# A change to a kernel

A Trainium2 kernel in raw Bass. Each change is traced through the code before it is run; then its result is given, and at the end why.

## The inputs

From the reference program:

~~~python
D_MODEL = 1024
BATCH = 1
SEQ = 256
DEPTH = 1
CTX_LEN = 256
GRID_W = 64
HEAD_DIM = 64
GQA_HEADS = 8
GQA_KV_HEADS = 2
GQA_GROUP = GQA_HEADS // GQA_KV_HEADS
DIFF_HEADS = 4
DIFF_V_DIM = 2 * HEAD_DIM
MIX_WIDTH = GQA_HEADS * HEAD_DIM + DIFF_HEADS * DIFF_V_DIM
A_Q_COLS = GQA_HEADS * HEAD_DIM
A_KV_COLS = GQA_KV_HEADS * HEAD_DIM
B_QK_COLS = DIFF_HEADS * 2 * HEAD_DIM
B_V_COLS = DIFF_HEADS * DIFF_V_DIM
QKV_COLS = A_Q_COLS + 2 * A_KV_COLS + 2 * B_QK_COLS + B_V_COLS
Q_BLOCK = 128
ROPE_THETA = 10000.0
N_EXPERTS = 32
TOP_K = 4
D_FF = D_MODEL
SWIGLU_ALPHA = 1.702
SWIGLU_LIMIT = 7.0
EXPERT_BLOCK = 128
N_MOD = 6
EPS = 1e-6
DEPTH_2 = 2
N_MIXERS = 2
N_RET = (DEPTH_2 + 1) // 2
N_S5 = DEPTH_2 // 2
RET_HEADS = 4
RET_DK = D_MODEL // RET_HEADS
RET_DV = 2 * RET_DK
RET_QK = RET_HEADS * RET_DK
RET_V = RET_HEADS * RET_DV
RET_PROJ = 2 * RET_QK + 2 * RET_V
RET_CHUNK = 128
ROPE_BASE = 10000.0
S5_GROUP = 16
S5_GROUPS = D_MODEL // S5_GROUP
S5_STATE = 64
def setup_inputs(seed=0):
    out = dict(first_inputs(seed))
    for name, value in second_inputs(seed + 1).items():
        if name != "x":
            out[name + "_2"] = value
    return out
def setup_inputs(seed=0):
    import zlib
    import numpy as np
    out = dict(_drawn_inputs(seed))
    spreads = {}
    factors = {'g_attn': 3.538,
     'gqa_q_norm': 8.0,
     'gqa_k_norm': 8.0,
     'b_router': 3.978,
     'b_in': 8.0,
     'b_out': 8.0,
     's5_lam_re_2': 64.0,
     's5_log_dt_2': 16.211,
     's5_b_re_2': 25.743,
     's5_b_im_2': 24.979,
     's5_c_re_2': 23.706,
     's5_c_im_2': 28.024,
     'ffn_conv_b_2': 5.172,
     'final_norm_g_2': 7.944,
     'diff_subln': 3.825,
     's5_lam_im_2': 5.839}
    for name, (base, spread) in spreads.items():
        noise = np.random.default_rng([zlib.crc32(name.encode()), seed]).standard_normal(out[name].shape)
        drawn = base * np.exp(spread * noise) if base else spread * noise
        out[name] = __import__('jax').numpy.asarray(drawn.astype(out[name].dtype))
    for name, factor in factors.items():
        out[name] = (out[name] * factor).astype(out[name].dtype)
    return out
~~~

## The kernel

This version passes the check below. Parts that the changes do not touch are left out, as marked.

~~~python
from contextlib import ExitStack
import numpy as np
import concourse.bass as bass
from concourse import mybir
F32 = mybir.dt.float32
I32 = mybir.dt.int32
U32 = mybir.dt.uint32
ALU = mybir.AluOpType
ACT = mybir.ActivationFunctionType
AX_X = mybir.AxisListType.X
P = 128
T = 256
TT = T // P
# ... lines 14 to 23 left out
E = 32
# ... lines 25 to 38 left out
ALPHA = 1.702
# ... lines 40 to 44 left out
KF = FF // P
# ... lines 46 to 62 left out
BANK = 512
# ... lines 64 to 140 left out
PRODUCTS = {1: ("A11", "B11"), 2: ("A12", "B21"), 3: ("S4", "B22"), 4: ("A22", "T4"), 5: ("S1", "T1"),
            6: ("S2", "T2"), 7: ("S3", "T3")}
# ... lines 143 to 147 left out
SEVEN_UP = (1,)
SEVEN_DOWN = (1,)
GATE_PAIRS = {layer: [0] + [m for s in range(6, 11) for m in (2 * s - 10, 2 * s - 11)] for layer in SEVEN_UP}
# ... lines 151 to 174 left out
def plan():
# ... lines 176 to 179 left out
        turn.update(among=banks, next=0)
# ... lines 181 to 199 left out
        for key in keys:
            slabs[key] = turn["chunks"]
    chunk(("norm", 1))
    for key in MOD_KEYS[:4]:
# ... lines 204 to 208 left out
    for key in SUMMED[:2]:
        slab(key, 0)
    slab("qb", 2)
    for key in SUMMED[2:4]:
        slab(key, 0)
    slab("kb", 4)
    for key in SUMMED[4:SUMMED_1]:
# ... lines 216 to 225 left out
        for key in ATT_SLABS[t]:
# ... lines 227 to 234 left out
    for key in GAP_KEYS[:2]:
# ... lines 236 to 238 left out
    for key in GAP_KEYS[2:]:
# ... lines 240 to 246 left out
    for key in MOD_KEYS[24:26]:
# ... lines 248 to 255 left out
        for key in SUMMED[SUMMED_1 + 2 * s:SUMMED_1 + 2 * s + 2]:
# ... lines 257 to 264 left out
    def ffn(layer):
# ... lines 266 to 278 left out
        for s in range(0, 8, 2):
            if layer in SEVEN_DOWN:
                seven([("down", layer, s), ("down", layer, s + 1)], SEVEN if s else TOGETHER)
                if s == 0:
                    take_turns(4, 5, 6, 7)
            else:
                slab(("down", layer, s), 1)
                slab(("down", layer, s + 1), 1)
# ... lines 287 to 321 left out
    for key in SLAB_KEYS[SLABS_1:]:
# ... lines 323 to 334 left out
    def __init__(self, eng, sem, base=0):
        self.eng, self.sem, self.base, self.n = eng, sem, base, 0
    def mark(self, ins):
        ins.then_inc(self.sem, 1)
        self.n += 1
    def link(self, ins):
        self.mark(ins)
        self.eng.wait_ge(self.sem, self.base + self.n)
def transformer_blocks_kernel(nc, small, const, xT, cT, pos, w_ada, w_qkv, w_o, w_router, w_in,
# ... lines 344 to 346 left out
    with ctx:
        def sb(name, shape, dt=F32):
            return ctx.enter_context(nc.sbuf_tensor(name, shape, dt))
        def sem(name):
            return ctx.enter_context(nc.semaphore(name))
# ... lines 352 to 365 left out
        psum = ctx.enter_context(nc.psum_tensor("psum", [P, 8, BANK], F32))
# ... lines 367 to 432 left out
        gate = cut(TT, E)
# ... lines 434 to 472 left out
        val = cut(KF, T)
        after_val = cut.at
        conv = after_decay[:, 0:4 * T].rearrange("p (a b) -> p a b", b=2 * T)
        conv_t = after_decay[:, 4 * T:8 * T].rearrange("p (a b) -> p a b", b=2 * T)
# ... lines 477 to 498 left out
        s5_g = flat(ring[:, HELD[0]:HELD[0] + 2, :]).rearrange("p (u c n) -> p u c n", u=S5_PAIRS, c=2)
        s5_c_pow = flat(ring[:, HELD[2]:HELD[2] + 2, :]).rearrange("p (u c n) -> p u c n", u=S5_PAIRS, c=2)
        at = CONST["rope_perm"][0]
        assert CONST["fold"][0] - at >= 1024
        spare = consts[:, at:at + 1024]
        c_t = [spare[:, 512 * n:512 * n + 512].rearrange("p (a b) -> p a b", b=GROUP) for n in range(2)]
        b_block = after_decay.rearrange("p (c u n) -> p c u n", c=2, n=32)
        tab_t, tab_u = spare[:, 0:BANK], spare[:, BANK:2 * BANK]
        in_frame = spare.rearrange("p (c u t) -> p c u t", c=2, t=S5_CHUNKS)
        scanned = after_decay[:, 0:1024].rearrange("p (c u t) -> p c u t", c=2, t=S5_CHUNKS)
        states = [state_0, state_1]
# ... lines 510 to 517 stand in the diff
        down_sums = [sum_room[:, 2 * SLAB - 3 * KF // 2 * P:], sum_room[:, 0:down_set]]
        gates_at = [conv.rearrange("p a (m t) -> p (a m) t", t=T), rstd]
        up_tokens = flat(sq[:]).rearrange("p (n k t) -> p n k t", n=4, t=P)
        down_tokens = arena[:, after_val:after_val + KF // 2 * 4 * P].rearrange("p (n k t) -> p n k t", n=4, t=P)
        first_product, with_sixth, with_seventh, with_fifth = (spare[:, T * n:T * n + T] for n in range(4))
        assert after_val + KF // 2 * 4 * P + up_set <= ARENA
        def up_weights(layer, s):
            w = slab(("up", layer, s))
            s3, s2, s4 = (up_sums[s % 2][:, D * n:D * n + D].rearrange("p (k m) -> p k m", m=T) for n in range(3))
            return {"A11": w[:, 0:4, 0:T], "A12": w[:, 4:8, 0:T], "A21": w[:, 0:4, T:BANK], "A22": w[:, 4:8, T:BANK],
                    "S1": w[:, 0:4, T:BANK], "S2": s2, "S3": s3, "S4": s4}
        def down_weights(layer, s):
            w = [slab(("down", layer, s + n)) for n in range(2)]
# ... lines 531 to 538 left out
        def down_blocks():
            b = {f"B{j + 1}{l + 1}": val[:, j:KF:2, P * l:P * l + P] for j in range(2) for l in range(2)}
            return b | {f"T{n + 1}": down_tokens[:, n] for n in range(4)}
        def up_out(s, i, l):
            m = 4 * s + 2 * i
            out = val[:, m:m + 2, :] if m < KF else gates_at[s % 2][:, 2 * i:2 * i + 2, :]
# ... lines 545 to 628 left out
        ret_sq = sem("ret_sq")
        ret_sq_paired = sem("retention_squares_added_in_pairs")
        ret_sq_summed = sem("retention_squares_added_over_tiles")
        ret_guess = sem("ret_guess")
        ret_done = sem("ret_done")
        rout_ready = sem("rout_ready")
        rout_added = sem("rout_added")
        val_ready = sem("val_ready")
        conv_start = sem("conv_start")
        conv_ready = sem("conv_ready")
        conv_tanh = sem("conv_tanh")
        act_ready = sem("act_ready")
        weights_summed = sem("weights_summed")
        tokens_summed = sem("tokens_summed")
        pair_copied = sem("finished_pairs_copied")
        first_copied = sem("first_product_copied_beside_the_second")
        down_added = sem("down_product_added_to_x")
        s5_dt = sem("s5_dt")
        s5_exp = sem("s5_exp")
        s5_angle = sem("s5_angle")
        s5_ab = sem("s5_ab")
        s5_b_turned = sem("s5_b_turned")
        s5_b_copied = sem("s5_b_copied")
        s5_b_powers = sem("s5_b_powers")
        s5_g_turned = sem("s5_g_turned")
        s5_g_copied = sem("s5_g_copied")
        s5_c_powers = sem("s5_c_powers")
        s5_zeroed = sem("s5_zeroed")
        s5_d_copied = sem("s5_d_copied")
# ... lines 658 to 676 left out
        class ExpertSems:
            def __init__(self):
# ... lines 679 to 691 left out
                self.act_ready = sem("expert_act_ready")
# ... lines 693 to 698 left out
        def source(key):
# ... lines 700 to 718 left out
            if kind == "down":
# ... lines 720 to 737 left out
        def two(ap):
            return ap.rearrange("p (a b) -> p a b", a=2)
# ... lines 740 to 750 left out
        def summed_tokens(kind, layer, n):
            before = sum(4 * (at in SEVEN_UP) + 6 * (at in SEVEN_DOWN) for at in range(layer))
            return before + n + (4 if kind == "down" else 0)
# ... lines 754 to 756 left out
        def slab_left(eng, key):
            if key in SUMMED:
                eng.wait_ge(mod_summed, SUMMED.index(key) + 1)
            elif key in MOD_NUMBER:
                eng.wait_ge(rows_used, MOD_NUMBER[key] + 1)
            elif key in EARLY_KEYS:
# ... lines 763 to 790 left out
        NORM_AFTER = {
            2: [[("wo0", 0)], [("wo0", 1)], [("wo1", 0)], [("wo1", 1)]],
            5: [[], [], [(("rout", 2), 0)], [(("rout", 3), 0)]],
            6: [[(("down", 0, 2 * s + a), 0) for a in range(2)] for s in range(4)],
# ... lines 795 to 798 left out
        def summed(i):
            return (0, 2, 5, 6, 7, 8).index(i) + 1
        def norm_turn(i):
            return NORM_ORDER.index(i)
# ... lines 803 to 809 left out
        block = ctx.enter_context(nc.Block())
        @block.sync
        def _(sp):
# ... lines 813 to 843 left out
            def pair_left(i, j):
                if j < 2:
                    sp.wait_ge(moe.product_ready, i * 6 - 2)
                elif j < 4:
                    sp.wait_ge(moe.rows_done, i * 4)
                elif j < 6:
# ... lines 850 to 884 left out
            def last_pair_left(j):
                if j < 2:
                    sp.wait_ge(moe.product_ready, 6 * PAIRS - 2)
                elif j < 4:
# ... lines 889 to 904 left out
            for n, key in enumerate(SLAB_KEYS[SLABS_1:]):
# ... lines 906 to 908 left out
                elif isinstance(FREED[key], int):
# ... lines 910 to 920 left out
        @block.tensor
        def _(pe):
# ... lines 923 to 1078 left out
            for t in range(KEY_TILES):
# ... lines 1080 to 1086 left out
                for i in ROPES_AFTER[t]:
# ... lines 1088 to 1090 left out
                    elif i < 4:
# ... lines 1092 to 1111 left out
            def turn(n, maps):
# ... lines 1113 to 1115 left out
                elif n == 1:
# ... lines 1117 to 1241 left out
            nc.tensor.matmul(b[:, 0:E], con("before"), mask[:, 0, :], start=True, stop=True)
            nc.tensor.matmul(b[:, E:2 * E], con("ones"), mask[:, 0, :], start=True, stop=False)
            nc.tensor.matmul(b[:, E:2 * E], con("before"), mask[:, 1, :], start=False, stop=True)
# ... lines 1245 to 1248 left out
            for t in range(TT):
                ins = nc.tensor.matmul(bank(("gates", 0))[0:E, t * P:t * P + P], gate[:, t, :],
# ... lines 1251 to 1275 left out
            def experts(s, halves, i, full, tile, first=False, wide=False, last_pair=False):
# ... lines 1277 to 1280 left out
                def rows(j, act, k_tiles, n_slabs, banks, j0):
# ... lines 1282 to 1289 left out
                    if halved and last:
                        order.sort(key=lambda t: (t[0] >= k_tiles // 2, banks.index(t[1])))
                    elif last or halves == 1:
                        order.sort(key=lambda t: banks.index(t[1]))
# ... lines 1294 to 1309 left out
                def down(j):
# ... lines 1311 to 1343 left out
                pe.wait_ge(s.act_ready, i * 2 + 1)
                down(4)
                pe.wait_ge(s.act_ready, i * 2 + 2)
                pe.wait_ge(s.gates_copied, i + 1)
                down(5)
# ... lines 1349 to 1369 left out
            def pair_full(i):
                def full(j):
                    if (i, j) in HELD_SLABS:
                        n = HELD_SLABS.index((i, j))
# ... lines 1374 to 1378 left out
            def pair_tile(i):
                def tile(j, k_tiles, kk, n0):
                    if (i, j) not in HELD_SLABS:
                        return tile_in_ring(j, k_tiles, kk, n0)
                    for tile_k, at, w in held_w[HELD_SLABS.index((i, j))]:
# ... lines 1384 to 1428 left out
            for step in RET_STEPS:
# ... lines 1430 to 1448 left out
                elif kind == "ro":
# ... lines 1450 to 1493 left out
                            ins = nc.tensor.matmul(psum[32 * q:32 * q + 32, 4 + j // 4, P * (j % 4):P * (j % 4) + P],
                                                   b_block[:, c, 4 * j + q, :], s5_c_pow[:, 4 * j + q, c, :],
                                                   start=(c == 0), stop=(c == 1))
                ins.then_inc(s5_k_summed, 1)
            def first_blocks(layer):
                def ready(name, k):
                    if name[0] == "T":
                        n = {"T1": 1, "T3": 2, "T2": 3, "T4": 4}[name]
                        pe.wait_ge(tokens_summed, summed_tokens("up", layer, n))
                    else:
                        pe.wait_ge(h_ready, H_BASE[5 + 2 * layer] + 4 * int(name[1]) - 3 + k)
                return ready
            def last_pairs(layer):
                def ready(k):
                    pe.wait_ge(tokens_summed, summed_tokens("down", layer, (GATE_PAIRS[layer].index(k) + 1) // 2 + 1))
                return ready
            def ffn(layer):
                if layer == 0:
                    pe.wait_ge(rout_added, 1)
                    modulation_rows(MOD_KEYS[32])
                if layer:
                    copied(pe, (("glu", 1), 0))
                    keep_busy(6)
                norm(5 + 2 * layer)
                if layer:
                    keep_busy(8)
                if layer == 0:
                    turn_b()
                    for key in MOD_KEYS[33:]:
# ... lines 1523 to 1535 left out
                if layer in SEVEN_DOWN:
                    for s in range(0, 8, 2):
                        for n in range(2):
                            arrived(("down", layer, s + n))
                        if s:
                            seven_products(("down", layer, s), down_weights(layer, s), down_blocks())
                        else:
                            products_together(("down", layer, s), down_weights(layer, s), down_blocks(),
                                              GATE_PAIRS[layer], last_pairs(layer))
                    return
                for s in range(8):
                    features(("down", layer, s), lambda k: val[:, k, :], 1, k_tiles=KF, m_tiles=1,
                             first=(lambda k: pe.wait_ge(act_ready, 11 * layer + k // 2 + 1)) if s == 0 else None)
# ... lines 1549 to 1639 left out
        @block.scalar
        def _(act):
# ... lines 1642 to 1652 left out
            def norm(i, begun=0):
# ... lines 1654 to 1656 left out
                elif i == 0:
# ... lines 1658 to 1670 left out
            def last_gain(n):
                for k in (2 * n, 2 * n + 1):
                    ins = nc.scalar.activation(h2[:, k, :], x[:, k, :], ACT.Copy, scale=sml("g_final2")[:, k:k + 1])
                ins.then_inc(x_scaled, 1)
            logarithms = {guess_ready: 0, qk_guess: 0, ret_guess: 0}
            def guesses(pairs, n, signal):
                done = ln_of(signal)
                for out, src in pairs:
                    nc.scalar.activation(out, src, ACT.Ln, scale=1.0 / n, bias=con("eps")).then_inc(done, 1)
                    logarithms[signal] += 1
                act.wait_ge(done, logarithms[signal])
                for out, _ in pairs:
                    nc.scalar.activation(out, out, ACT.Exp, scale=-0.5).then_inc(signal, 1)
# ... lines 1684 to 1689 left out
            def scale_and_shift(i):
                _, out, row, shift = NORMS[i]
                act.wait_ge(affine_ready, AFFINE[i])
                for k in range(KD):
                    act.wait_ge(normed_ready, 4 * norm_turn(i) + k // 2 + 1)
                    nc.scalar.activation(out[:, k, :], out[:, k, :], ACT.Identity,
                                         scale=aff[:, row, k:k + 1], bias=shift[:, k:k + 1]
                                         ).then_inc(h_ready, 1)
            def copy_rows(group):
                if group == 2:
                    act.wait_ge(q_normed, 3)
                elif group == 3:
                    act.wait_ge(q_ready, 9)
                elif group < 6 and group:
                    read_ready(act, ("cols", group - 2))
                act.wait_ge(rows_used, GROUP_END[group])
                nc.scalar.activation(rows_of(group), psum[:, ROWS_BANK[group], :], ACT.Copy).then_inc(rows_copied, 1)
            act.wait_ge(small_in, 16)
            for n, name in enumerate(("cond", "cond2")):
                w = SMALL[name][1]
                ins = nc.scalar.activation(tiny[:, 500 + 16 * n:500 + 16 * n + w], sml(name), ACT.Tanh, scale=0.5)
# ... lines 1711 to 1723 left out
            def copy(key, out, width=BANK, scale=1.0):
# ... lines 1725 to 1728 left out
                read_done(nc.scalar.activation(out, src, ACT.Copy, scale=scale), key)
            copy(("qa", 0), q_all[:, 0:2, :])
            copy(("qa", 1), q_all[:, 2:4, :])
            copy(("kva", 0), k_all[:, 0, :])
# ... lines 1733 to 1736 left out
            copy(("kva", 1), v_all[:, :, 0:P])
            copy(("qb", 0), q_all[:, 4:6, :])
            copy(("qb", 1), q_all[:, 6:8, :])
            for i in range(4):
                copy(("kb", i), k_all[:, 1 + i, :])
            act.wait_ge(qknorm_ready, 3)
            guesses([(y, psum[:, 4 + i, :]) for i, y in enumerate(QK_RSTD)], HD, qk_guess)
            for i in range(4):
                if i == 3:
                    copy_rows(2)
                copy(("vb", i), v_all[:, i, P:P + BANK])
            def probabilities(u):
# ... lines 1749 to 1751 left out
                nc.scalar.activation(probs[:, u % 4, :], psum[:, 4 + u % 2, :], ACT.Exp,
                                     bias=soft[:, u, 0:1], scale=ATT_SCALE, accum_out=soft[:, u, 1:2]
                                     ).then_inc(probs_ready, 1)
            def copy_turned(t, a):
                n = turns_of(t)[a][0]
                act.wait_ge(pt_written, n + 1)
                if t % 2 == 0:
                    if 4 <= t < 8:
                        read_ready(act, ("oa", t // 2 - 2))
                    elif t >= 8:
# ... lines 1762 to 1764 left out
                nc.scalar.activation(turned_at(t, a)[:, :, b * P:b * P + P], src, ACT.Copy).then_inc(pt_ready, 1)
            def copy_values(t):
                if t % 2 and t > 1:
                    i = (t - 3) // 2
                    copy(values_of(i), mix[:, i, :], T)
            probabilities(0)
            probabilities(1)
            for t in range(STEPS):
# ... lines 1773 to 1780 left out
                if t == BIAS_STEP:
                    read_ready(act, ("bias", 0))
                    read_done(nc.scalar.activation(sml("b_in").rearrange("p (n k) -> p n k", k=DOWN_TILES),
                                                   bank(("bias", 0)).rearrange("p (k n) -> p n k", n=P), ACT.Copy),
# ... lines 1785 to 1795 left out
            copy(("router", 0), gates_t, T)
            for c in range(4):
# ... lines 1798 to 1803 left out
                read_done(nc.scalar.activation(h_rows.rearrange("q (s k p) -> q s k p", s=2, k=UP_TILES),
                                               bank(key).rearrange("q (s p k) -> q s k p", s=2, k=UP_TILES), ACT.Copy),
# ... lines 1806 to 1808 left out
            read_done(nc.scalar.activation(gates_t[0:E, :], bank(("gates", 0))[0:E, 0:T], ACT.Copy), ("gates", 0))
            def copy_bank(s, out, src, signal):
                nc.scalar.activation(out, src, ACT.Copy).then_inc(signal, 1)
# ... lines 1812 to 1817 left out
            def experts(s, halves, i, last=False):
# ... lines 1819 to 1825 left out
                for n in range(2):
                    act.wait_ge(s.glu_ready, i * 2 + n + 1)
                    half_of = slice(4 * n, 4 * n + 4)
                    nc.scalar.activation(tanh_of(n, width), glu[:, half_of, 0:width], ACT.Tanh,
                                         scale=ALPHA / 2).then_inc(s.tanh_ready, 1)
# ... lines 1831 to 1848 left out
            nc.scalar.activation(rstd[:, 2, :], half(("norm", 3), 0), ACT.Ln, scale=1.0 / D, bias=norm_eps
# ... lines 1850 to 1852 left out
            nc.scalar.activation(rstd[:, 2, :], rstd[:, 2, :], ACT.Exp, scale=-0.5).then_inc(guess_ready, 1)
# ... lines 1854 to 1858 left out
            for s in range(4):
                for t in range(TT):
# ... lines 1861 to 1863 left out
                    read_done(nc.scalar.activation(v_of_head, bank(key), ACT.Copy, accum_out=v_mean[:, n:n + 1]), key)
                    copied(act, key)
                    own.link(nc.scalar.activation(v_mean[:, 8 + n:9 + n], v_mean[:, n:n + 1], ACT.Copy,
                                                  scale=-1.0 / BANK))
                    nc.scalar.activation(v_of_head, v_of_head, ACT.Identity, bias=v_mean[:, 8 + n:9 + n]
# ... lines 1869 to 1872 left out
                elif s == 1:
                    act.wait_ge(s5_dt, 2)
                    nc.scalar.activation(s5[:, 1, :], s5[:, 1, :], ACT.Exp).then_inc(s5_exp, 1)
                elif s == 2:
# ... lines 1877 to 1879 left out
            for s in range(4):
                for c in range(2):
# ... lines 1882 to 1888 left out
                    nc.scalar.activation(rot[:, n % 2, :], bank(key), ACT.Tanh, scale=0.5).then_inc(ret_tanh, 1)
            nc.scalar.preload_act_table_set(LN_AND_EXP)
            act.wait_ge(ret_gate, 8)
            for step in RET_STEPS:
# ... lines 1893 to 1895 left out
                elif kind == "ro":
# ... lines 1897 to 1901 left out
                elif kind == "rvar":
                    guess(step, rstd[:, 3 * (h % 2), :], T, 512, ret_guess)
            def copy_g(part):
                act.wait_ge(s5_g_turned, part + 1)
                for n in range(4):
                    at = PART * part + 2 * n
                    ins = nc.scalar.activation(s5_g[:, at:at + 2].rearrange("p u c n -> p (u c n)"),
                                               psum[:, 4 + n, :], ACT.Copy)
                ins.then_inc(s5_g_copied, 1)
            def copy_k():
                act.wait_ge(s5_zeroed, 1)
                act.wait_ge(s5_k_summed, 1)
                for q in range(4):
                    src = flat(psum[32 * q:32 * q + 32, 4:6, :]).rearrange("p (j n) -> p j n", n=P)
                    for lag in range(LAG):
                        ins = nc.scalar.activation(s5_k[32 * lag:32 * lag + 32, q:S5_PAIRS:4, 32 * lag:P],
                                                   src[:, :, 0:P - 32 * lag], ACT.Copy)
                ins.then_inc(s5_k_copied, 1)
            def copy_first(key, m_tiles):
                unit, _ = UNITS[key]
                if unit:
                    copied(act, (UNIT_KEYS[unit - 1], 2))
                read_ready(act, (key, 1))
                ins = nc.scalar.activation(first_product[:, 0:P * m_tiles], product(key, 1, m_tiles), ACT.Copy)
                if UNITS[key][1] is TOGETHER:
                    ins.then_inc(first_copied, 1)
                else:
                    read_done(ins, (key, 1))
            def conv_begin(layer, n):
                m = GATE_PAIRS[layer][n]
                s, i, gate = gate_pair(m)
                w = sml("conv_w").rearrange("p (l c k) -> p l c k", l=2, c=3)[:, layer]
# ... lines 1934 to 1948 stand in the diff
                act.wait_ge(act_ready, 11 * layer + 2 * group + 1)
                if group:
                    act.wait_ge(tokens_summed, summed_tokens("down", layer, group))
                nc.scalar.activation(pair_copy[:, 0:2 * len(at), :], val[:, 2 * at.start:2 * at.stop, :], ACT.Copy
                                     ).then_inc(pair_copied, 1)
            def seven_up(layer):
                done = 0
                for s in range(11):
                    late = range(done, done + pairs_of(s - 1))
                    done += len(late)
                    for n in late[:1]:
                        if n:
                            pair_tanh(layer, n - 1)
                        conv_begin(layer, n)
                    copy_first(("up", layer, s), 2)
                    for n in late[1:]:
# ... lines 1965 to 1974 stand in the diff
                if layer in SEVEN_UP:
                    seven_up(layer)
                    for s in range(0, 8, 2):
                        copy_first(("down", layer, s), 1)
                    return
                if layer == 0:
                    act.wait_ge(s5_b_turned, 1)
                    for c in range(2):
                        ins = nc.scalar.activation(flat(b_turned[:, c]), psum[:, 4 + c, :], ACT.Copy)
                    ins.then_inc(s5_b_copied, 1)
                    copy_rows(8)
                w = sml("conv_w").rearrange("p (l c k) -> p l c k", l=2, c=3)[:, layer]
                b = sml("conv_b").rearrange("p (l k) -> p l k", l=2)[:, layer]
                for s in range(11):
                    for c in range(2):
                        n = 2 * s + c
                        key = (("up", layer, s), c)
                        if n < 11:
                            copy(key, val[:, 2 * n:2 * n + 2, :])
# ... lines 1994 to 1996 left out
                        if m >= 2:
                            act.wait_ge(act_ready, 11 * layer + m - 1)
                        for a in range(2):
                            k = 2 * m + a
                            ins = nc.scalar.activation(conv[:, m % 2, a * T:a * T + T], half(key, a), ACT.Identity,
                                                       scale=w[:, 2, k:k + 1], bias=b[:, k:k + 1])
# ... lines 2003 to 2008 left out
                if layer == 0:
                    for q in range(4):
                        for lag in range(LAG):
                            out = d_lag[32 * lag:32 * lag + 32, :].rearrange("p (j q) -> p j q", q=4)[:, :, q]
                            ins = nc.scalar.activation(out, sml("s5_d")[32 * q:32 * q + 32, :], ACT.Copy)
                    ins.then_inc(s5_d_copied, 1)
            def tanh(layer, m):
                act.wait_ge(conv_ready, 11 * layer + m + 1)
                nc.scalar.activation(conv_t[:, m % 2, :], conv[:, m % 2, :], ACT.Tanh, scale=0.5
# ... lines 2018 to 2022 left out
            for part in range(S5_PARTS):
                key = (("s5in", part // 2), part % 2)
                read_ready(act, key)
                src = two(bank(key)).rearrange("p m (t a) -> p m t a", a=LAG)
                for q in range(4 if part else 2):
                    for lag in range(LAG):
                        ins = nc.scalar.activation(u_lag[32 * lag:32 * lag + 32, lagged(part, q), :],
                                                   src[32 * q:32 * q + 32, :, :, lag], ACT.Copy)
# ... lines 2031 to 2033 left out
            def gelu_square(part):
                key = ("s5y", part)
                read_ready(act, key)
                nc.scalar.activation(y_of(part), bank(key), ACT.Square, scale=float(np.sqrt(0.044715))
                                     ).then_inc(s5_sq, 1)
            def even_lags(part):
                act.wait_ge(s5_gelu, part + 1)
                for lag in (0, 2):
                    for q in range(4):
                        ins = nc.scalar.activation(
                            y5[32 * q:32 * q + 32, 2 * part:2 * part + 2, :].rearrange("p m (t a) -> p m t a", a=LAG)
                            [:, :, :, lag], y_lag[32 * lag:32 * lag + 32, lagged(part, q), :], ACT.Copy)
                ins.then_inc(s5_y_even, 1)
            gelu_square(0)
            for part in range(S5_PARTS):
                act.wait_ge(s5_gelu_in, part + 1)
                nc.scalar.activation(y_of(part), y_of(part), ACT.Tanh, scale=GELU_C).then_inc(s5_gelu_t, 1)
# ... lines 2051 to 2055 left out
            for s in range(2):
                for c in range(2):
                    copy((("glu", s), c), gl[:, 4 * s + 2 * c:4 * s + 2 * c + 2, :], scale=0.25)
            for s in range(2, 4):
                for c in range(2):
# ... lines 2061 to 2063 left out
                    nc.scalar.activation(u5[:, 2 * n:2 * n + 2, :], two(bank(key)), ACT.Tanh, scale=0.25)\
# ... lines 2065 to 2071 left out
        @block.vector
        def _(dve):
# ... lines 2074 to 2128 left out
            def modulation(group):
# ... lines 2130 to 2137 left out
                elif group == 0:
# ... lines 2139 to 2178 left out
            own.link(V.tensor_tensor(lam[:, 4:5], lam[:, 3:4], lam[:, 2:3], ALU.subtract))
# ... lines 2180 to 2187 left out
            for n_done, i in enumerate(i for after in ROPES_AFTER for i in after):
                key = ("rope", i)
                read_ready(dve, key)
                if i < 4:
                    dst, ps = q_all[:, 2 * i:2 * i + 2, :], two(bank(key))
# ... lines 2193 to 2241 left out
            for i in range(2):
# ... lines 2243 to 2246 left out
                own.link(V.tensor_tensor(o, o, two(y), ALU.mult))
# ... lines 2248 to 2283 left out
            V.tensor_tensor(top_e[:, :, 0:TOP_K], top[:, :, 0:TOP_K],
                            top[:, :, 0:1].to_broadcast([P, TT, TOP_K]), ALU.subtract).then_inc(top_ready, 1)
# ... lines 2286 to 2299 left out
            sum_choices(gate, onehot[1]).then_inc(mask_ready, 1)
# ... lines 2301 to 2324 left out
            def order_experts():
# ... lines 2326 to 2335 left out
                own.link(V.tensor_tensor(place_of, place_of, is_hot, ALU.subtract))
                own.link(V.scalar_tensor_tensor(out=place_of, in0=is_cold, scalar=float(1 - SORTED), in1=place_of,
                                                op0=ALU.mult, op1=ALU.add))
                own.mark(V.tensor_tensor(is_cold, is_cold, is_hot, ALU.subtract))
# ... lines 2340 to 2364 left out
            def experts(s, halves, i, experts_of, b, next_experts=None, wide=False, next_wide=False):
# ... lines 2366 to 2371 left out
                for h, (at, size, slots) in enumerate(shares(2, b, wide)):
                    e = one(experts_of[h % halves])
                    for t in range(TT):
                        step.mark(V.tensor_scalar(gsel[:, t, at:at + size], slots,
                                                  slot_of[:, t, e], gate[:, t, e], ALU.is_equal, ALU.mult))
# ... lines 2377 to 2410 left out
                def gated(n):
# ... lines 2412 to 2414 left out
                    V.tensor_tensor(l_e, l_e, t_e, ALU.mult).then_inc(s.act_ready, 1)
# ... lines 2416 to 2511 left out
            def reduce_angle(a, n, sin_out, cos_out):
                own.link(V.tensor_scalar(n, a, float(1 / TWO_PI), ROUND, ALU.mult, ALU.add))
                own.link(V.tensor_scalar(n, n, ROUND, None, ALU.subtract))
# ... lines 2515 to 2525 left out
            for n, (name, dst) in enumerate((("rq", rq), ("rk", rk))):
                for h in range(RET_HEADS):
                    key = ((name, h // 2), h % 2)
                    read_ready(dve, key)
                    a, b = two(rot[:, 0, :]), two(rot[:, 1, :])
                    own.mark(V.tensor_tensor(a, two(bank(key)), over_tiles(cos2, 2), ALU.mult))
                    read_done(V.tensor_tensor(b, two(bank(key)), over_tiles(sin2, 2), ALU.mult), key)
                    dve.wait_ge(dve_step, own.n)
                    copied(dve, key)
                    own.mark(V.tensor_tensor(dst[:, 2 * h, :], a[:, 0, :], b[:, 1, :], ALU.subtract))
# ... lines 2536 to 2563 left out
            own.link(V.tensor_tensor(row(12), row(12), row(13), ALU.subtract))
            own.link(V.tensor_tensor(row(9), row(12), row(11), ALU.mult))
            for n in range(2):
# ... lines 2567 to 2571 left out
                own.mark(V.tensor_tensor(powers(n + 2)[0], row(0), pow_t, ALU.subtract))
# ... lines 2573 to 2577 left out
            own.mark(V.tensor_tensor(powers(4)[0], row(0), pow_t, ALU.subtract))
# ... lines 2579 to 2595 left out
            for step in RET_STEPS:
# ... lines 2597 to 2603 left out
                elif kind == "rs":
# ... lines 2605 to 2615 left out
                elif kind == "ro":
# ... lines 2617 to 2623 left out
                elif kind == "rvar":
# ... lines 2625 to 2651 left out
            def first_sums(layer):
                b = up_blocks()
                def sub(out, a, c):
                    return V.tensor_tensor(b[out], b[a], b[c], ALU.subtract)
                at = summed_tokens("up", layer, 0)
                dve.wait_ge(h_ready, H_BASE[5 + 2 * layer] + 4)
                sub("T1", "B12", "B11").then_inc(tokens_summed, 1)
                dve.wait_ge(h_ready, H_BASE[5 + 2 * layer] + 8)
                sub("T3", "B22", "B12").then_inc(tokens_summed, 1)
                dve.wait_ge(tokens_summed, at + 1)
                sub("T2", "B22", "T1").then_inc(tokens_summed, 1)
                dve.wait_ge(tokens_summed, at + 3)
                sub("T4", "B21", "T2").then_inc(tokens_summed, 1)
            def plus_product(key, p, m_tiles, a, out):
                read_ready(dve, (key, p))
                a, src = a[:, 0:P * m_tiles], product(key, p, m_tiles)
                if len(out.shape) == 3:
                    a, src = two(a), two(src)
# ... lines 2670 to 2677 left out
                read_done(plus_product(key, 7, m_tiles, with_sixth, with_seventh), (key, 7))
                own.link(plus_product(key, 5, m_tiles, with_sixth, with_fifth))
                copied(dve, (key, 7))
                return plus_product(key, 5, m_tiles, with_seventh, out)
            def sums_together(key):
                dve.wait_ge(first_copied, 1)
                own.link(plus_product(key, 6, 1, first_product, with_sixth))
                own.mark(plus_product(key, 7, 1, with_sixth, with_seventh))
                own.link(plus_product(key, 5, 1, with_sixth, with_fifth))
                own.link(plus_product(key, 5, 1, with_seventh, product(key, 5, 1)))
            def lagged_sums(layer, n):
                m = GATE_PAIRS[layer][n]
# ... lines 2690 to 2696 stand in the diff
                        own.mark(V.scalar_tensor_tensor(out=cv[:, a, lag:T], in0=gate[:, a, 0:T - lag],
                                                        scalar=w[:, 2 - lag, k:k + 1], in1=cv[:, a, lag:T],
                                                        op0=ALU.mult, op1=ALU.add))
                    dve.wait_ge(dve_step, own.n)
                V.memset(tiny[:, 499:500], 0.0).then_inc(conv_ready, 1)
# ... lines 2702 to 2708 stand in the diff
                v = flat(val[:, 2 * m:2 * m + 2, :])
                V.scalar_tensor_tensor(out=v, in0=cv, scalar=0.5, in1=v, op0=ALU.mult, op1=ALU.mult
                                       ).then_inc(act_ready, 1)
                dve.wait_ge(act_ready, 11 * layer + n + 1)
            def pair_sums(layer, group):
                at = pairs_in(group)
                b = {name: block[:, at.start:at.stop, :] for name, block in down_blocks().items()}
                for j, l in ((1, 2), (2, 1), (2, 2)):
                    b[f"copy{j}{l}"] = pair_copy[:, j - 1:2 * len(at):2, P * l - P:P * l]
                def sub(out, a, c):
                    return V.tensor_tensor(b[out], b[a], b[c], ALU.subtract)
                dve.wait_ge(pair_copied, 6 * SEVEN_DOWN.index(layer) + group + 1)
                own.link(sub("T1", "copy12", "B11"))
# ... lines 2722 to 2727 stand in the diff
                for s in range(11):
                    key = ("up", layer, s)
                    late = range(done, done + pairs_of(s - 1))
                    done += len(late)
                    for n in late[:1]:
                        lagged_sums(layer, n)
                    with_sixth_product(key, 2)
                    for n in late[:1]:
                        if n:
                            finish_pair(layer, n - 1)
                    read_done(with_seventh_and_fifth(key, 2, up_out(s, 1, 1)), (key, 5))
                    for n in late[1:]:
                        lagged_sums(layer, n)
                    read_done(plus_product(key, 2, 2, first_product, up_out(s, 0, 0)), (key, 2))
                    read_done(plus_product(key, 4, 2, with_seventh, up_out(s, 1, 0)), (key, 4))
                    if s == 10:
                        read_done(plus_product(key, 3, 2, with_fifth, up_out(s, 0, 1)), (key, 3))
                    for n in late[1:]:
                        pair_sums(layer, (n - 1) // 2)
# ... lines 2747 to 2762 stand in the diff
                    if s == 6:
                        add_squares(6 + 2 * layer)
                    gate = mod2[:, layer, 40 + s:42 + s]
                    def add(p, i, l):
                        at = x[:, s + i, P * l:P * l + P]
                        read_done(V.scalar_tensor_tensor(out=at, in0=product(key, p, 1), scalar=gate[:, i:i + 1],
                                                         in1=at, op0=ALU.mult, op1=ALU.add), (key, p))
                    if s == 0:
                        sums_together(key)
                    else:
                        with_sixth_product(key, 1)
# ... lines 2774 to 2782 left out
            def ffn(layer):
# ... lines 2784 to 2793 left out
                for m in range(11):
# ... lines 2795 to 2797 left out
                    ps = two(bank(key))
                    cv = two(conv[:, m % 2, :])
                    for lag in (1, 2):
                        for a in range(2):
                            k = 2 * m + a
                            ins = V.scalar_tensor_tensor(out=cv[:, a, lag:T], in0=ps[:, a, 0:T - lag],
                                                         scalar=w[:, 2 - lag, k:k + 1], in1=cv[:, a, lag:T],
# ... lines 2805 to 2818 left out
            def add_down(layer):
                keys = [(("down", layer, s), 0) for s in range(8)]
# ... lines 2821 to 2825 left out
            def finish(layer, m):
                dve.wait_ge(conv_tanh, 11 * layer + m + 1)
                t, cv = conv_t[:, m % 2, :], conv[:, m % 2, :]
                n = m
                own.link(V.scalar_tensor_tensor(out=t, in0=t, scalar=1.0, in1=cv, op0=ALU.add, op1=ALU.mult))
                copied(dve, (("up", layer, n // 2), n % 2))
                v = flat(val[:, 2 * m:2 * m + 2, :])
                V.scalar_tensor_tensor(out=v, in0=t, scalar=0.5, in1=v, op0=ALU.mult, op1=ALU.mult
                                       ).then_inc(act_ready, 1)
                dve.wait_ge(act_ready, 11 * layer + m + 1)
# ... lines 2836 to 2839 left out
            src = two(bank(key)).rearrange("p m (t a) -> p m t a", a=LAG)
# ... lines 2841 to 2852 left out
            def to_frame(part):
# ... lines 2854 to 2861 left out
                own.link(V.tensor_tensor(in_frame[:, 1], in_frame[:, 1], scanned[:, 0], ALU.subtract))
# ... lines 2863 to 2866 left out
            def from_frame(part):
# ... lines 2868 to 2872 left out
                own.mark(V.tensor_tensor(out[:, 0], out[:, 0], in_frame[:, 1], ALU.subtract))
# ... lines 2874 to 2921 left out
        @block.gpsimd
        def _(pool):
# ... lines 2924 to 2986 left out
            for n in range(2):
# ... lines 2988 to 2990 left out
                for lag in range(LAG):
                    p_r, p_i = powers(LAG - lag)
                    times(b_power[:, 0], b_power[:, 1], b_turned[:, 0, of_half], b_turned[:, 1, of_half],
                          p_r[:, of_half], p_i[:, of_half], (ALU.subtract, ALU.add))
# ... lines 2995 to 2999 left out
            times(c_f[0][:, 0], c_f[0][:, 1], c_in5[:, 0], c_in5[:, 1], s5[:, 8, :], s5[:, 9, :],
                  (ALU.subtract, ALU.add))
            own.link(G.tensor_scalar(c_f[0][:, 1], c_f[0][:, 1], -1.0, None, ALU.mult))
            for lag in range(LAG):
                if lag:
                    times(c_f[lag % 2][:, 0], c_f[lag % 2][:, 1], c_f[1 - lag % 2][:, 0], c_f[1 - lag % 2][:, 1],
                          *powers(1), (ALU.add, ALU.subtract))
# ... lines 3007 to 3011 left out
            def square(c_new, s_new, ch, sh):
# ... lines 3013 to 3016 left out
                own.mark(G.tensor_tensor(c_new, c_new, w, ALU.subtract))
# ... lines 3018 to 3025 left out
            while n < S5_CHUNKS:
# ... lines 3027 to 3029 left out
                for g in range(0, S5_PAIRS, pairs):
# ... lines 3031 to 3039 left out
                    own.mark(G.tensor_tensor(hi_c, hi_c, t, ALU.subtract))
# ... lines 3041 to 3044 left out
            pool.wait_ge(act_ready, 11)
# ... lines 3046 to 3072 left out
            def last_but_one_pairs():
                b = {name: block[:, 7:9, :] for name, block in down_blocks().items()}
                pool.wait_ge(act_ready, 11 + 9)
                own.mark(G.tensor_tensor(b["T1"], b["B12"], b["B11"], ALU.subtract))
                own.link(G.tensor_tensor(b["T3"], b["B22"], b["B12"], ALU.subtract))
                own.link(G.tensor_tensor(b["T2"], b["B22"], b["T1"], ALU.subtract))
                pool.wait_ge(tokens_summed, summed_tokens("down", 1, 4))
                G.tensor_tensor(b["T4"], b["B21"], b["T2"], ALU.subtract).then_inc(tokens_summed, 1)
            def weight_sums(key, a, free=None):
                def add(out, x0, x1, op):
                    return G.tensor_tensor(a[out], a[x0], a[x1], op)
                n = 4 * UNITS[key][0]
                add("S3", "A11", "A21", ALU.subtract).then_inc(weights_summed, 1)
                pool.wait_ge(weights_summed, n + 1)
                add("S1", "A21", "A22", ALU.add).then_inc(weights_summed, 1)
# ... lines 3088 to 3095 stand in the diff
            def in_place(key):
                pool.wait_ge(ring_full[SLOT[key]], FULL[key])
            read_ready(pool, ("s5y", S5_PARTS - 1))
            for s in range(11):
                in_place(("up", 1, s))
                if s >= 2:
# ... lines 3102 to 3107 stand in the diff
                weight_sums(("down", 1, s), down_weights(1, s), (("down", 1, s), 6) if s else None)
def kernel(**inputs):
    import concourse.bacc as bacc
    from concourse.bass_utils import run_bass_kernel_spmd
    a = {k: np.asarray(v) for k, v in inputs.items()}
    def columns(v):
        return v.reshape(-1, P).T
    def lay(v):
        return np.ascontiguousarray(v)
    heads = np.arange(512).reshape(2, 4, HD).transpose(1, 0, 2).reshape(-1)
    w_qkv = a["w_qkv"][0]
    w_qkv = np.concatenate([w_qkv[:, heads], w_qkv[:, 512:]], 1)
# ... lines 3120 to 3159 left out
    for name, v in arrays.items():
# ... lines 3161 to 3167 left out
~~~

## The check

Each version is built for the chip and then run in the instruction-level simulator with its race detector on. The run must end, and the outputs must be finite and agree with the reference within bounds. A version can fail by a data race, a semaphore race, a deadlock, NaN or inf, wrong values, a read of memory that it has not written, or a refusal by the build. The simulator fills memory that was never written with NaN and refuses most reads of bytes that still belong to an earlier tile.

## Change 1, to the kernel above

~~~diff
--- before.py
+++ after.py
@@ -510,8 +510,9 @@
         decay_t = flat(sq[:]).rearrange("p (u t) -> p u t", t=S5_CHUNKS)
         d_eye = spare.rearrange("p (u n) -> p u n", n=32)
         sum_room = flat(ring[:, HELD[2]:HELD[2] + 2, :])
-        conv_sums = psum[:, 4:6, :]
+        conv_sums = [psum[:, b, :] for b in (4, 5) * 5 + (6,)]
         pair_copy = flat(psum[:, 6:8, :]).rearrange("p (m t) -> p m t", t=T)
+        last_copy = [psum[:, b, :].rearrange("p (m t) -> p m t", t=T) for b in (7, 4)]
         up_set = 3 * D
         down_set = 2 * KF // 2 * P
         up_sums = [arena[:, after_val + KF // 2 * 4 * P:][:, 0:up_set], sum_room[:, 0:up_set]]
@@ -1934,15 +1935,17 @@
                 b = sml("conv_b").rearrange("p (l k) -> p l k", l=2)[:, layer]
                 for p in (5, 4) if i else (2, 3):
                     copied(act, (("up", layer, s), p))
-                if n >= 2:
+                if n == 10:
+                    act.wait_ge(tokens_summed, summed_tokens("down", layer, 4))
+                elif n >= 2:
                     act.wait_ge(act_ready, 11 * layer + n - 1)
                 for a in range(2):
                     k = 2 * m + a
-                    nc.scalar.activation(conv_sums[:, n % 2, a * T:a * T + T], gate[:, a, :], ACT.Identity,
+                    nc.scalar.activation(conv_sums[n][:, a * T:a * T + T], gate[:, a, :], ACT.Identity,
                                          scale=w[:, 2, k:k + 1], bias=b[:, k:k + 1]).then_inc(conv_start, 1)
             def pair_tanh(layer, n):
                 act.wait_ge(conv_ready, 11 * layer + n + 1)
-                nc.scalar.activation(conv_t[:, n % 2, :], conv_sums[:, n % 2, :], ACT.Tanh, scale=0.5
+                nc.scalar.activation(conv_t[:, n % 2, :], conv_sums[n], ACT.Tanh, scale=0.5
                                      ).then_inc(conv_tanh, 1)
             def copy_pairs(layer, group):
                 at = pairs_in(group)
@@ -1965,10 +1968,15 @@
                         pair_tanh(layer, n - 1)
                         conv_begin(layer, n)
                         copy_pairs(layer, (n - 1) // 2)
-                for n in range(done, 11):
-                    pair_tanh(layer, n - 1)
-                    conv_begin(layer, n)
+                pair_tanh(layer, 8)
+                conv_begin(layer, 9)
+                conv_begin(layer, 10)
+                pair_tanh(layer, 9)
                 pair_tanh(layer, 10)
+                for n in (9, 10):
+                    m = GATE_PAIRS[layer][n]
+                    act.wait_ge(act_ready, 11 * layer + n + 1)
+                    nc.scalar.activation(last_copy[n - 9], val[:, 2 * m:2 * m + 2, :], ACT.Copy).then_inc(pair_copied, 1)
             def ffn(layer):
                 norm(5 + 2 * layer, 3 * layer)
                 apply(5 + 2 * layer)
@@ -2690,7 +2698,7 @@
                 gate = gate_pair(m)[2]
                 w = sml("conv_w").rearrange("p (l c k) -> p l c k", l=2, c=3)[:, layer]
                 dve.wait_ge(conv_start, 22 * layer + 2 * n + 2)
-                cv = two(conv_sums[:, n % 2, :])
+                cv = two(conv_sums[n])
                 for lag in (1, 2):
                     for a in range(2):
                         k = 2 * m + a
@@ -2702,7 +2710,7 @@
             def finish_pair(layer, n):
                 m = GATE_PAIRS[layer][n]
                 dve.wait_ge(conv_tanh, 11 * layer + n + 1)
-                t, cv = conv_t[:, n % 2, :], conv_sums[:, n % 2, :]
+                t, cv = conv_t[:, n % 2, :], conv_sums[n]
                 own.link(V.scalar_tensor_tensor(out=cv, in0=t, scalar=1.0, in1=cv, op0=ALU.add, op1=ALU.mult))
                 for p in (2, 3, 4, 5):
                     copied(dve, (("up", layer, m // 2), p))
@@ -2722,6 +2730,21 @@
                 own.mark(sub("T3", "B22", "copy12"))
                 own.link(sub("T2", "copy22", "T1"))
                 sub("T4", "copy21", "T2").then_inc(tokens_summed, 1)
+            def last_sums(layer, n):
+                m, copy = GATE_PAIRS[layer][n], last_copy[n - 9]
+                b = {name: block[:, m, :] for name, block in down_blocks().items()}
+                def sub(out, a, c):
+                    return V.tensor_tensor(out, a, c, ALU.subtract)
+                dve.wait_ge(pair_copied, 6 * SEVEN_DOWN.index(layer) + n - 4)
+                own.link(sub(b["T1"], copy[:, 0, P:T], b["B11"]))
+                own.mark(sub(b["T3"], b["B22"], copy[:, 0, P:T]))
+                own.link(sub(b["T2"], copy[:, 1, P:T], b["T1"]))
+                ins = sub(b["T4"], copy[:, 1, 0:P], b["T2"])
+                if n == 9:
+                    own.mark(ins)
+                else:
+                    dve.wait_ge(tokens_summed, summed_tokens("down", layer, 5))
+                    ins.then_inc(tokens_summed, 1)
             def seven_up(layer):
                 first_sums(layer)
                 done = 0
@@ -2747,16 +2770,13 @@
                         finish_pair(layer, n - 1)
                     if s < 10:
                         read_done(plus_product(key, 3, 2, with_fifth, up_out(s, 0, 1)), (key, 3))
-                for n in range(done, 11):
-                    lagged_sums(layer, n)
-                    finish_pair(layer, n - 1)
+                lagged_sums(layer, 9)
+                finish_pair(layer, 8)
+                lagged_sums(layer, 10)
+                finish_pair(layer, 9)
                 finish_pair(layer, 10)
-                b = {name: block[:, 9:11, :] for name, block in down_blocks().items()}
-                own.link(V.tensor_tensor(b["T1"], b["B12"], b["B11"], ALU.subtract))
-                own.mark(V.tensor_tensor(b["T3"], b["B22"], b["B12"], ALU.subtract))
-                own.link(V.tensor_tensor(b["T2"], b["B22"], b["T1"], ALU.subtract))
-                dve.wait_ge(tokens_summed, summed_tokens("down", layer, 5))
-                V.tensor_tensor(b["T4"], b["B21"], b["T2"], ALU.subtract).then_inc(tokens_summed, 1)
+                last_sums(layer, 9)
+                last_sums(layer, 10)
             def seven_down(layer):
                 for s in range(0, 8, 2):
                     key = ("down", layer, s)
@@ -3088,8 +3108,6 @@
                 pool.wait_ge(weights_summed, n + 2)
                 add("S2", "S1", "A11", ALU.subtract).then_inc(weights_summed, 1)
                 pool.wait_ge(weights_summed, n + 3)
-                if key == ("down", 1, 2):
-                    last_but_one_pairs()
                 if free:
                     read_ready(pool, free)
                 add("S4", "A12", "S2", ALU.subtract).then_inc(weights_summed, 1)
@@ -3102,6 +3120,8 @@
                     read_ready(pool, (("up", 1, s - 2), 3))
                 weight_sums(("up", 1, s), up_weights(1, s))
             for s in range(0, 8, 2):
+                if s == 2:
+                    last_but_one_pairs()
                 for n in range(2):
                     in_place(("down", 1, s + n))
                 read_ready(pool, (("down", 1, s - 4) if s >= 4 else ("up", 1, 8 + s // 2), 3))
~~~

### Trace

**Step 1. Hunks in order.**
- Buffers: `conv_sums` becomes a list, with n=0..9 alternating banks 4 and 5 and n=10 in bank 6. `last_copy` is bank 7 for n=9 and bank 4 for n=10. `pair_copy` keeps banks 6 and 7.
- `conv_begin`: n=10 waits on `tokens_summed` instead of `act_ready`. The activation output is `conv_sums[n]`.
- `pair_tanh`: its source is `conv_sums[n]`.
- ScalarE `seven_up` tail: tanh 8, begin 9, begin 10, tanh 9, tanh 10, then two copies into `last_copy`, each with a `pair_copied` increment.
- `lagged_sums`, `finish_pair`: indexing only.
- New `last_sums`: T1..T4 for one pair, with `pair_copied` and `tokens_summed`.
- VectorE `seven_up` tail: an explicit order, then `last_sums(9)` and `last_sums(10)` in place of the 9:11 block.
- GpSimd: `last_but_one_pairs()` leaves `weight_sums` and runs before the s=2 weights.

**Step 2. Numbers.** Layer 0 is in neither seven-list, so `summed_tokens("up",1,k)` = k and `summed_tokens("down",1,k)` = 4+k. The four up sums give 1..4. `pair_sums` groups 0..3 run at n = 2, 4, 6, 8 and give 5..8. GpSimd's group gives 9 and the last group gives 10. PE's `last_pairs` waits for 9 at n=7,8 and for 10 at n=9,10. `GATE_PAIRS` ends 8, 7, 10, 9, so n=9 is m=10 and n=10 is m=9.

**Step 3. Bank 6 at `conv_begin(10)`.** Can group 3 still be reading `pair_copy`? ScalarE waits for `tokens_summed` 8, raised by group 3's T4. T1, T3 and T2 are waited for before T4 by `own.link`, whose count includes the mark. T4 itself reads copy21 and raises 8 on completion. The wait closes bank 6. Value 8 cannot come from GpSimd, which waits for 8 before its own T4.

**Step 4. Banks 4, 5 and 7.** `conv_begin(9)` waits for `act_ready` 19, which is `finish_pair(7)`, the previous user of bank 5. The copy for n=9 writes bank 7 after `act_ready` 21, and ScalarE has already passed the wait for 8, so group 3's reads are over. The copy for n=10 writes bank 4 after `act_ready` 22; the last user, n=8, signalled 20. Meanwhile VectorE may be reading bank 7 in `last_sums(9)`, a different bank. During tanh 9 (bank 5) VectorE works on banks 4 and 6; during tanh 10 (bank 6) it works on bank 5. No shared bank is found.

**Step 5. `conv_t`.** tanh 9 overwrites half 1, last used by n=7. It waits for `conv_ready` 21, raised after `lagged_sums(9)`, which follows `finish_pair(7)` and its wait on `act_ready`. tanh 10 waits for `conv_ready` 22, raised after `finish_pair(8)` on VectorE. Both halves are free.

**Step 6. Is there a cycle?** ScalarE reaches `conv_begin(10)` after issuing `copy_pairs` for group 3, so VectorE's `pair_sums(3)` can run and raise 8. The products 5, 4, 2 and 3 of slab 10 are read before that on VectorE. VectorE's `lagged_sums(10)` needs `conv_start` 44, which this provides. `last_sums` waits for `pair_copied` 5 and 6. Copies for groups 0..3 gave 4, and the new copies give 5 and 6 from one engine in order. No cycle.

**Step 7. GpSimd move.** `last_but_one_pairs` waits for `act_ready` 20 and tokens 8. Neither needs the s=2 weight sums, and the s=0 sums are issued before it. PE's down s=0 needs token 9, which GpSimd now gives before waiting for slabs 2 and 3. It only moves earlier.

**Step 8. Arithmetic of `last_sums`.** `copy[:,0,P:T]` is B12, `copy[:,1,P:T]` is B22, and `copy[:,1,0:P]` is B21. T1 = B12−B11, T3 = B22−B12, T2 = B22−T1 and T4 = B21−T2 match the removed block. Shapes are [128,128] throughout. Each instruction has at most one PSUM tensor input: T3 takes B22 from SBUF, and T2 and T4 take a T block from SBUF. Legal.

**Step 9. Where is the wait for token 9?** The removed lines were `dve.wait_ge(tokens_summed, summed_tokens("down", layer, 5))` and only then the T4 `tensor_tensor(...).then_inc(tokens_summed, 1)`. The new code first runs `ins = sub(b["T4"], ...)`, which puts the instruction into VectorE's stream. For n=10 it then emits `dve.wait_ge(tokens_summed, ... 5)` and calls `ins.then_inc(tokens_summed, 1)`. The increment attaches to the instruction already emitted, so the stream is T4 (+1 on completion), then wait ≥ 9. The wait no longer stands in front of the increment.

**Step 10. Does something else order VectorE's increment after GpSimd's?** VectorE's tail waits on `conv_start`, `conv_tanh`, `act_ready`, `pair_copied`, its own steps and `copied` reads of up products. ScalarE's tail waits for tokens 8, not 9. GpSimd's T4 signals only `tokens_summed`. None of these waits carries GpSimd's T4. With tokens at 8, either engine may raise 9. PE waits for 9 before reading T blocks 7 and 8, and VectorE's increment can meet that wait while GpSimd's T1..T4 for 7:9 are unfinished. VectorE's trailing wait for 9 can also be met by its own increment. Printed timing probably lets GpSimd go first, since it starts at `act_ready` 20, but that is no ordering.

**Step 11. Remaining points.** The n=9 T4 mark is waited for by the first `own.link` in `last_sums(10)`, so token 10 covers it. PE cannot pass down s=0 without token 10, so later use of banks 4..7 follows these reads. The exact TOGETHER banks are in left-out lines.

**Step 12. Weighing.** Banks, counts and formulas hold. The fault is that two engines increment `tokens_summed` unordered, with PE's wait at 9 open to either. A stale read of T blocks by PE would be a consequence on some schedules. The unordered increments exist on every schedule, so the race detector should report a semaphore race first.

Verdict before the run: it fails with a semaphore race (chance of passing: 5 in 100).

### Result

The version failed with a semaphore race.

~~~text
SemaphoreRace: DVE (I-10117) increments semaphore 195:tokens_summed from 9 to 10 and is not ordered after PE (I-5678)'s wait for it >= 9, which can be met by Pool (I-10765) (incremented it to 9) and also by this update: on hardware the wait may pass after either.
~~~

## Trying a fix

Steps 9 and 10 found this. I-10117 is VectorE's T4 in `last_sums(1, 10)`, raising `tokens_summed` from 9 to 10; I-10765 is GpSimd's T4, reaching 9; I-5678 is PE's wait for 9. VectorE's wait must precede its T4.

~~~diff
--- before.py
+++ after.py
@@ -2740,9 +2740,10 @@
                 own.mark(sub(b["T3"], b["B22"], copy[:, 0, P:T]))
                 own.link(sub(b["T2"], copy[:, 1, P:T], b["T1"]))
+                if n == 10:
+                    dve.wait_ge(tokens_summed, summed_tokens("down", layer, 5))
                 ins = sub(b["T4"], copy[:, 1, 0:P], b["T2"])
                 if n == 9:
                     own.mark(ins)
                 else:
-                    dve.wait_ge(tokens_summed, summed_tokens("down", layer, 5))
                     ins.then_inc(tokens_summed, 1)
             def seven_up(layer):
~~~

The wait for 9 now stands before T4, so VectorE's increment to 10 follows GpSimd's to 9, which PE's wait counts. Counts stay 8, 9, 10. GpSimd needs only `act_ready` 20 and token 8, both given earlier, so no cycle appears. The remaining risk is a hidden clash between `last_copy` in banks 7 and 4 and product banks on left-out lines; it weighs little. Chance of passing: 89 in 100.

The patched version passed the check.

The patched version passed, so the race is gone in the simulator; it was not run on a chip. The patch cures the fault: T4 at n=10 again follows GpSimd's T4. VectorE gives up only an early T4. "VectorE's wait must precede its T4" is one way; any order after GpSimd's increment, or after PE's wait for 9, serves. "GpSimd needs only `act_ready` 20 and token 8" is false: its s=0 waits, for slabs and through `read_ready` for product 3 of `("up", 1, 8)`, come first.

## Why change 1 failed

The deciding rule is a settled one for a wait for at least a count. An increment that the wait did not count is safe when it is ordered after the wait, or after the increments that the wait counted.

Before the change, `dve.wait_ge` stood in front of the T4 `V.tensor_tensor`, which supplied the second order.

By the code a chip could be harmed: if VectorE came first, PE could read T blocks that Pool had not finished. That order was not run.

The trace in hindsight. The forecast was right. Step 9 decided it, by seeing that the wait no longer stands in front of T4; step 10 named the two engines and PE's wait.

Recounted: `summed_tokens("down", 1, 5)` is 9, PE's wait is 9 for n=7 and 8 and 10 for n=9 and 10, `conv_start` is 44, and the new copies bring `pair_copied` to 5 and 6.

Step 2's groups rest on the left-out `pairs_of`, step 4 does not weigh the product banks, which are on left-out lines, and step 11 names the left-out TOGETHER banks. Step 10 speaks of printed timing, but no timing is printed; its guess that Pool goes first fits the reported run. The patched version keeps the new bank layout and passed, so the check reported no fault in that layout; that settles nothing about the chip.

To carry over. When a shared counter is raised by two engines and an instruction is first stored in a variable, check that the wait ordering its increment is emitted before the instruction, because a wait between the call and `then_inc` does not order that increment.
